# A change to a kernel

A Trainium2 kernel in raw Bass. Each change is traced through the code before it is run; then its result is given, and at the end why.

## The inputs

From the reference program:

~~~python
D_MODEL = 2048
BATCH = 1
SEQ = 256
DEPTH = 1
MIX_WIDTH = D_MODEL
ATT_WIDTH = MIX_WIDTH // 2
HGRN_WIDTH = MIX_WIDTH - ATT_WIDTH
HEAD_DIM = 128
N_ATT_HEADS = ATT_WIDTH // HEAD_DIM
N_KV_GROUPS = 2
HEADS_PER_GROUP = N_ATT_HEADS // N_KV_GROUPS
KV_WIDTH = N_KV_GROUPS * HEAD_DIM
CMP_BLOCK = 32
CMP_STRIDE = 16
SEL_BLOCK = 64
N_SEL = 16
WINDOW = 512
Q_BLOCK = 64
FORCE_BONUS = 1.0e4
ROPE_THETA = 10000.0
HGRN_HEAD_DIM = 128
N_HGRN_HEADS = HGRN_WIDTH // HGRN_HEAD_DIM
HGRN_CHUNK = 64
N_EXPERT_GROUPS = 4
EXPERTS_PER_GROUP = 8
N_EXPERTS = N_EXPERT_GROUPS * EXPERTS_PER_GROUP
EXPERT_TOP_K = 2
D_EXPERT = 512
IN_COLS = ATT_WIDTH + 6 * KV_WIDTH + 3 * N_ATT_HEADS + 4 * HGRN_WIDTH
EPS = 1e-6
kernel_name = 'hybrid_nsa_hgrn2_hmoe_block'
_drawn_inputs = setup_inputs
def setup_inputs(seed: int = 0) -> dict:
    key = jax.random.key(seed)
    ks = jax.random.split(key, 32)
    f32 = jnp.float32
    def nrm(k, shape, scale):
        return jax.random.normal(k, shape, f32) * scale
    L, D = DEPTH, D_MODEL
    offset = jax.random.randint(ks[2], (BATCH, 1), 0, 1024, dtype=jnp.int32)
    return {
        'x': nrm(ks[0], (BATCH, SEQ, D), 1.0),
        'c': nrm(ks[1], (BATCH, D), 1.0),
        'positions': offset + jnp.arange(SEQ, dtype=jnp.int32)[None, :],
        'w_ada': nrm(ks[3], (L, D, 6 * D), 0.5 * D ** -0.5),
        'b_ada': nrm(ks[4], (L, 6 * D), 0.02),
        'g_pre_mix': 1.0 + nrm(ks[5], (L, D), 0.05),
        'g_post_mix': 1.0 + nrm(ks[6], (L, D), 0.05),
        'g_pre_ffn': 1.0 + nrm(ks[7], (L, D), 0.05),
        'g_post_ffn': 1.0 + nrm(ks[8], (L, D), 0.05),
        'w_in': nrm(ks[9], (L, D, IN_COLS), D ** -0.5),
        'w_out': nrm(ks[10], (L, MIX_WIDTH, D), MIX_WIDTH ** -0.5),
        'cmp_pe_k': nrm(ks[11], (L, CMP_BLOCK, HEAD_DIM), 0.02),
        'cmp_w1_k': nrm(ks[12], (L, CMP_BLOCK * HEAD_DIM, HEAD_DIM), (CMP_BLOCK * HEAD_DIM) ** -0.5),
        'cmp_w2_k': nrm(ks[13], (L, HEAD_DIM, HEAD_DIM), HEAD_DIM ** -0.5),
        'cmp_pe_v': nrm(ks[14], (L, CMP_BLOCK, HEAD_DIM), 0.02),
        'cmp_w1_v': nrm(ks[15], (L, CMP_BLOCK * HEAD_DIM, HEAD_DIM), (CMP_BLOCK * HEAD_DIM) ** -0.5),
        'cmp_w2_v': nrm(ks[16], (L, HEAD_DIM, HEAD_DIM), HEAD_DIM ** -0.5),
        'hgrn_lb_logits': nrm(ks[17], (L + 1, HGRN_WIDTH), 0.5),
        'hgrn_g_norm': 1.0 + nrm(ks[18], (L, HGRN_WIDTH), 0.05),
        'w_group': nrm(ks[19], (L, D, N_EXPERT_GROUPS), D ** -0.5),
        'b_group': nrm(ks[20], (L, N_EXPERT_GROUPS), 0.01),
        'w_router': nrm(ks[21], (L, D, N_EXPERTS), D ** -0.5),
        'b_router': nrm(ks[22], (L, N_EXPERTS), 0.01),
        'w_gate': nrm(ks[23], (L, N_EXPERT_GROUPS, EXPERTS_PER_GROUP, D, D_EXPERT), D ** -0.5),
        'w_up': nrm(ks[24], (L, N_EXPERT_GROUPS, EXPERTS_PER_GROUP, D, D_EXPERT), D ** -0.5),
        'w_down': nrm(ks[25], (L, N_EXPERT_GROUPS, EXPERTS_PER_GROUP, D_EXPERT, D), D_EXPERT ** -0.5),
    }
def setup_inputs(seed=0):
    import zlib
    import numpy as np
    out = dict(_drawn_inputs(seed))
    spreads = {}
    factors = {'g_post_ffn': 3.885,
     'cmp_pe_k': 64.0,
     'cmp_pe_v': 8.0,
     'b_group': 3.158,
     'b_router': 6.414}
    for name, (base, spread) in spreads.items():
        noise = np.random.default_rng([zlib.crc32(name.encode()), seed]).standard_normal(out[name].shape)
        drawn = base * np.exp(spread * noise) if base else spread * noise
        out[name] = jnp.asarray(drawn.astype(out[name].dtype))
    for name, factor in factors.items():
        out[name] = (out[name] * factor).astype(out[name].dtype)
    return out
~~~

## The kernel

This version passes the check below. Parts that the changes do not touch are left out, as marked.

~~~python
from contextlib import ExitStack
import numpy as np
import concourse.bass as bass
from concourse import mybir
ALU = mybir.AluOpType
ACT = mybir.ActivationFunctionType
AX = mybir.AxisListType.X
F32 = mybir.dt.float32
I32 = mybir.dt.int32
U32 = mybir.dt.uint32
P = 128
D = 2048
S = 256
TT = S // P
KT = D // P
# ... lines 16 to 20 left out
BLK = 512
NC_CMP = 15
CMP_LEN, CMP_STRIDE = 32, 16
NGRP, EPG = 4, 8
NE = NGRP * EPG
FE = 512
CAP = 64
EPS = 1e-6
SCALE = float(HD) ** -0.5
# ... lines 30 to 33 left out
ADA_BLOCKS = 6 * D // BLK
COL_V_SLC, COL_HQ, COL_HI = 1792, 2584, 4632
# ... lines 36 to 39 left out
ROPE_TILES = [(TKC, 5), (0, 1), (2, 2), (4, 3), (6, 4), (TKS, 7), (TKW, 9)]
# ... lines 41 to 63 left out
BY_ACT = [k0 + i for k0, n in CHUNKS for i in range(n // 2, n)]
HEAD_COL = COL_HQ + 128
C_ID, C_NEG, C_UP, C_LEV, C_CNEG, C_C01, C_IOTA, C_SUM, C_INVF = 0, 128, 256, 384, 576, 608, 640, 704, 864
# ... lines 67 to 72 stand in the diff
    t = np.zeros((P, C_COLS), np.float32)
    r = np.arange(P)
    t[:, C_ID:C_ID + P] = np.eye(P)
# ... lines 76 to 82 left out
    for tt in range(TT):
# ... lines 84 to 111 left out
        self.sem = sem
        self.n = 0
class Lane:
# ... lines 115 to 117 left out
        self.last = None
    def do(self, ins, sig=None):
        sig = sig or self.own
        ins.then_inc(sig.sem, 1)
        sig.n = sig.n + 1
        self.last = (sig, sig.n)
    def settle(self):
        sig, n = self.last
        self.eng.wait_ge(sig.sem, n)
def block_kernel(nc, a, out):
    late_sums = nc.dram_tensor("late_sums", [4 * KT, P], F32, kind="Internal").ap()
    late_rows = nc.dram_tensor("late_rows", [4 * KT, P], F32, kind="Internal").ap()
    with ExitStack() as ctx:
# ... lines 131 to 133 left out
        def sig(name):
            if name in STAGE_OF:
                stages, n = STAGE_OF[name]
                counted = sig(stages)
                assert counted.n == n - 1, name
                return counted
            if name not in sems:
                sems[name] = Signal(ctx.enter_context(nc.semaphore(name)))
            return sems[name]
        def wait(eng, name, n=1):
            if name in STAGE_OF:
                name, n = STAGE_OF[name]
            eng.wait_ge(sig(name).sem, n)
        def inc(ins, name):
            counted = sig(name)
            ins.then_inc(counted.sem, 1)
            counted.n = counted.n + 1
        ring = sb("ring", [P, HB, 8, BLK])
        RX = sb("RX", [P, 4096])
        RH = sb("RH", [P, 4096])
        RT = sb("RT", [P, 32, 256])
        body = sb("body", [P, 5120 + D + 2 * BLK + D])
        RN, RG1, wide, RG0 = body[:, 0:5120], body[:, 5120:7168], body[:, 7168:8192], body[:, 8192:10240]
# ... lines 157 to 163 left out
        st = sb("st", [P, 64])
# ... lines 165 to 169 left out
        cwo = sb("cwo", [P, TT, NE])
        wk = sb("wk", [P, TT, 2])
        flag = sb("flag", [P, 1], I32)
        x_t = RX[:, :].rearrange("p (t d) -> p t d", t=TT)
        hT = RH[:, :].rearrange("p (k t) -> p k t", k=KT)
        ident = cst[:, C_ID:C_ID + P]
# ... lines 176 to 191 left out
        w2 = RG1[:, 1024:1280].rearrange("p (v o) -> p v o", v=2)
        cmph = RG1[:, 1280:1600].rearrange("p (v o) -> p v o", v=2)
        vc4 = RG1[:, 1600:1856].rearrange("p (g o) -> p g o", g=KVG)
        kcT = RG1[:, 1856:1888].rearrange("p (g c) -> p g c", g=KVG)
        row_sum, row_bias, row_gain, row_one = (RG1[:, 1024 + P * n:1024 + P * (n + 1)] for n in range(4))
        gnorm = RG1[:, 0:1024]
# ... lines 198 to 210 left out
        y_square, x2_square = RN[:, 3328:3328 + BLK], RN[:, 0:D]
# ... lines 212 to 217 left out
        ysum = RT[:, KT:2 * KT, :].rearrange("p a b -> p (a b)").rearrange("p (t d) -> p t d", t=TT)
        tokT = RN[:, 0:2048].rearrange("p (k s) -> p k s", k=KT)
        onehot = RN[:, 2048:2304].rearrange("p (t s) -> p t s", t=TT)
# ... lines 221 to 226 stand in the diff
        cw = cst[:, C_NEG:C_NEG + 2 * NE].rearrange("p (t e) -> p t e", t=TT)
        sel_rstd = cst[:, C_NEG + 2 * NE:C_NEG + 4 * NE].rearrange("p (t e) -> p t e", t=TT)
        rstd2 = st[:, 40:42]
# ... lines 230 to 232 left out
        dhid, dsil, dhidT = hid, sil, RN[:, 0:512]
        GB = [4, 5, 6]
        posi = RG0[:, 3 * S:4 * S].bitcast(I32)
# ... lines 236 to 242 stand in the diff
        def in_rows(w):
            return w.rearrange("p (q b) -> p b q", b=KB)
        def landed(eng, name):
            s, n = PLACE[name]
            eng.wait_ge(sig(f"landed{s}").sem, 16 * sum(TRANSFERS[s][0:n + 1]))
        def free(ins, name):
            ins.then_inc(sig(f"freed{PLACE[name][0]}").sem, 1)
# ... lines 250 to 252 left out
        def cols(w, c0, n=BLK):
            v = w.rearrange("(k p) c -> p k c", p=P)
            return [v[:, 0:8, bass.ds(c0, n)], v[:, 8:16, bass.ds(c0, n)]]
# ... lines 256 to 263 left out
        def _(sp):
# ... lines 265 to 274 left out
            def head(c, r):
# ... lines 276 to 280 left out
                for rows, landing in [(range(0, 2), f"landed{s}"), (range(2, 4), f"rest_landed{r}")]:
                    j0, j1 = rows[0], rows[-1] + 1
                    for m in range(2):
                        sp.dma_start(dst[:, j0:j1, m * w:(m + 1) * w],
                                     ada_k[:, 4 * r + j0:4 * r + j1, m * D + k0 * P:m * D + k0 * P + w]).then_inc(sig(landing).sem, 16)
            def first(q, h):
                send(("first", q, h), win_k[:, 4 * q + 2 * h:4 * q + 2 * h + 2, HEAD_COL:HEAD_COL + HEAD_TILES * P])
            def block_half(name, h):
                c0 = {"S0": 0, "S1": 512, "S2": 1024, "S3": 1536, "S4": 2048, "HIa": COL_HI, "HIb": COL_HI + 512,
                      "HGa": COL_HI + 1024, "HGb": COL_HI + 1536}[name]
                send((name, h), win_k[:, 8 * h:8 * h + 8, c0:c0 + BLK])
            def late(n):
                w, r = n // 4, n % 4
                send(("ada", n), ada_k[:, 4 * r:4 * r + 4, 2 * D + 1024 * w:2 * D + 1024 * (w + 1)])
# ... lines 295 to 409 left out
            for e in range(2, NE - 2):
# ... lines 411 to 415 left out
            last_pieces(NE - 1, NE - 2)
            sp.wait_ge(sig("expert_used").sem, (NE - 1) * HB + 3)
            sp.dma_start(RG1[:, :], late_rows[3 * KT:4 * KT, :].rearrange("(o k) p -> o (k p)", o=1).to_broadcast([P, D]))\
                .then_inc(sig("gain2_in").sem, 16)
            wait(sp, "flag_ready")
            over = nc.sync.value_load(flag[0:1, 0:1], min_val=0, max_val=2 * S)
            wait(sp, "expert_used", NE * HB)
            with sp.If(over > 0):
                with sp.Fori(0, NE) as e:
# ... lines 425 to 427 left out
                    for s in range(HB):
                        sp.wait_ge(sig(f"dense_landed{s}").sem, e * 16 + 16)
# ... lines 430 to 437 stand in the diff
        @block.tensor
        def _(pe):
# ... lines 440 to 443 left out
            inc(tr(bank[0][:, 0:P], vrow[:, 0, :], ident), "vectors_T0")
            def transpose_tokens(ready, src, tag):
                wait(pe, ready)
                for m in range(8):
                    if m >= 4:
                        wait(pe, f"{tag}_copied{m % 2}", (m - 4) // 2 + 1)
                    for j in range(4):
                        k, tt = 2 * m + j // 2, j % 2
                        last = tr(bank[1 + m % 4][:, j * P:(j + 1) * P], src[:, tt, k * P:(k + 1) * P], ident)
                    last.then_inc(sig(f"{tag}_T").sem, 1)
            def first_mod(rs):
                for r in rs:
# ... lines 456 to 459 left out
                    for js, m in [(range(4), 0), (range(4), 1)] if r < 3 else [(range(2), 0), (range(2), 1), (range(2, 4), 0), (range(2, 4), 1)]:
                        if js[0] == 2:
                            wait(pe, "rest_landed3", 32)
                        for j in js:
                            last = mm(bank[5 + m][32 * j:32 * j + 32, :], silc[:, 4 * r + j, :], w[:, j, m * BLK:(m + 1) * BLK],
                                      start=r == 0, stop=r == 3, skip_group_check=True)
                    free(last, ("head", 0, r))
            def constant_products(n, first_chunk=False):
                for _ in range(n):
                    mm(bank[0 if first_chunk else 7][:, S + 64:2 * S], ident, cst[:, C_UP:C_UP + 192], start=first_chunk, stop=True,
                       skip_group_check=True)
            def head_columns(c):
# ... lines 472 to 478 left out
                for j in range(2 * n):
                    last = mm(bank[7][:, S + 2 * k0 + j:S + 2 * k0 + j + 1], head_sums[c % 2][:, j * P:(j + 1) * P], ones[:, 0:1], start=c == 0, stop=True,
                              skip_group_check=True)
                last.then_inc(sig("column_sums").sem, 1)
            def late_row(w, out):
                pe.wait_ge(sig("part_ready").sem, 5 + w + 1)
                for j in range(4):
                    last = mm(out[32 * j:32 * j + 32, :], ones[:, 0:32], late_sum[w][:, j * S:(j + 1) * S], start=True, stop=True,
                              skip_group_check=True)
# ... lines 488 to 490 left out
            transpose_tokens("xn_ready", x_t, "x1")
            wait(pe, "vectors1_in", 16 * 4)
            inc(tr(bank[7][:, 0:V_ROWS], vrow[0:V_ROWS, 1, :], ident[0:V_ROWS, 0:V_ROWS]), "vectors_T1")
# ... lines 494 to 499 left out
            for c in range(5):
                k0, nk = CHUNKS[c]
                for k in range(k0, k0 + nk):
                    q, h = k // 4, k % 4 // 2
                    if k in BY_DVE:
                        wait(pe, "h_dve", BY_DVE.index(k) + 1)
                    else:
                        wait(pe, "h_act", BY_ACT.index(k) + 1)
# ... lines 508 to 513 left out
                    for n, t in enumerate(tiles):
# ... lines 515 to 517 left out
                        last = mm(half_, w[:, k % 2, t * P:(t + 1) * P], hT[:, k, :],
                                  start=k == 0 and (t == 0 or t % 2 == 1), stop=k == KT - 1, skip_group_check=True)
# ... lines 520 to 525 left out
            for r in range(4):
                for j in range(4):
                    k = 4 * r + j
                    last = mm(bank[4][32 * j:32 * j + 32, 0:S], wg24[:, k, :], hT[:, k, :], start=r == 0, stop=r == 3,
                              skip_group_check=True)
# ... lines 531 to 582 left out
            def level(n):
# ... lines 584 to 604 left out
                elif s == 32:
                    for h in range(NH):
                        for tt in range(TT):
                            for q in range(2):
                                t0 = tt * P + q * 64
                                last = mm(bank[3][64 * q:64 * q + 32, (tt * NH + h) * 32:(tt * NH + h + 1) * 32],
                                          zh[:, h, t0:t0 + 32], zh[:, h, t0 + 32:t0 + 64], start=True, stop=True,
                                          skip_group_check=True)
# ... lines 613 to 669 left out
            for v in range(2):
                c0, n = (256, 32) if v == 0 else (288, 160)
# ... lines 672 to 685 left out
            def scores(h):
                g = h // 4
                for br, tk in enumerate((TKS, TKW)):
# ... lines 689 to 693 left out
                    for tt in range(TT):
                        c0, n = (0, P) if tt == 0 else (P, 2 * P)
# ... lines 696 to 784 left out
            def keep_clock(n, b=4):
                for _ in range(n):
                    mm(bank[b][:, 0:P], ident, cst[:, C_UP:C_UP + P], start=True, stop=True)
# ... lines 788 to 824 left out
            def logits_summed(tt):
                wait(pe, f"halves_copied{tt}")
                inc(mm(bank[2][:, 64 * tt:64 * tt + 40], halves_T, cst[:, C_TWO:C_TWO + 40], start=True, stop=True,
                       skip_group_check=True), f"logits{tt}")
# ... lines 829 to 836 left out
            for tt in range(TT):
                for m in range(4):
                    wait(pe, "rec_gated", tt * NH + 4 * (m // 2) + 4)
                    for j in range(2):
                        h = 2 * m + j
                        last = tr(bank[OUT_BANKS[2 + tt][m // 2]][:, (m % 2) * 256 + j * P:(m % 2) * 256 + (j + 1) * P],
                                  orec[:, tt, h * P:(h + 1) * P], ident)
# ... lines 844 to 877 left out
            for m in range(3):
                for k in range(4 * m, 4 * m + 4):
                    mm(bank[GB[m]][:, (k % 4) * P:(k % 4 + 1) * P], x_t[:, 0, k * P:(k + 1) * P], onehot[:, 0, :],
                       start=k % 4 == 0, stop=False, skip_group_check=True)
# ... lines 882 to 885 left out
            keep_clock(3, 7)
            logits_summed(1)
            keep_clock(12, 7)
# ... lines 889 to 892 left out
            keep_clock(8, 7)
            def gather_part(n, m):
# ... lines 895 to 898 left out
                for k in range(4 * m, 4 * m + 4):
                    for tt in range(TT):
                        last = mm(bank[GB[m % 3]][:, (k % 4) * P:(k % 4 + 1) * P], x_t[:, tt, k * P:(k + 1) * P],
# ... lines 902 to 904 left out
            for m in range(3):
                for k in range(4 * m, 4 * m + 4):
                    last = mm(bank[GB[m]][:, (k % 4) * P:(k % 4 + 1) * P], x_t[:, 1, k * P:(k + 1) * P], onehot[:, 1, :],
                              start=False, stop=True, skip_group_check=True)
                last.then_inc(sig("gathered").sem, 1)
            def scatter(n, pieces=range(8)):
                if pieces[0] == 0:
                    pe.wait_ge(sig("ohwT_copied").sem, n)
                    pe.wait_ge(sig("rows_copied").sem, n * 4 + 2)
                for i in pieces:
                    if i >= 4:
                        pe.wait_ge(sig("scatter_added").sem, (n - 1) * 8 + (i - 3))
                    tt, c = i // 4, i % 4
                    mm(bank[4 + i % 4][:, :], ohwT[:, tt * P:(tt + 1) * P], rows[:, c * BLK:(c + 1) * BLK],
                       start=True, stop=True).then_inc(sig("scattered").sem, 1)
            def row_blocks(n, q, w, ks=range(8)):
                for i in ks:
                    k = 8 * (n % 2) + i
                    c = CAP * (k % 2)
                    last = mm(bank[n // 2][c:c + CAP, :], tokT[:, k, q * CAP:(q + 1) * CAP], w[:, i, :],
                              start=k < 2, stop=k >= KT - 2, skip_group_check=True)
                if ks[-1] == 7:
                    last.then_inc(sig("expert_used").sem, 1)
            def hidden_T():
# ... lines 929 to 934 stand in the diff
                    if n < 3:
                        pe.wait_ge(sig(f"odd_landed{n}").sem, 16 * (p + 1))
                    else:
                        pe.wait_ge(sig("expert_landed3").sem, 16 * e)
                    row_blocks(n, 1, ODD[n] if n < 3 else ring[:, n, :, :])
                pe.wait_ge(sig("ohw").sem, p + 1)
# ... lines 941 to 950 stand in the diff
                    for k in ks:
                        if b == 0 and k % 2 == 0:
                            pe.wait_ge(sig(f"expert_landed{4 + k // 2}").sem, e * 16 + 16)
                        wdn = ring[:, 4 + k // 2, :, :].rearrange("p (k a) b -> p k (a b)", k=2)[:, k % 2, :]
                        for n in (b, b + 2):
                            last = mm(bank[2 + b][64 * (n // 2):64 * (n // 2) + 64, :], hidT[:, k * CAP:(k + 1) * CAP],
# ... lines 957 to 962 stand in the diff
                    tt, c = i // 4, LAST_COLS[i % 4]
                    if i < 2:
                        pe.wait_ge(sig("last_rows").sem, i + 1)
                    if i == 2:
# ... lines 967 to 981 stand in the diff
                        wait(pe, "over_read")
                    for n in range(4):
# ... lines 984 to 1005 left out
                    if q == 1 and scatter_last:
                        pe.wait_ge(sig("scatter_added").sem, p * 8)
# ... lines 1008 to 1011 left out
                    if q == 1:
                        pe.wait_ge(sig("ohw").sem, p + 1)
                        for tt in range(TT):
                            last = tr(bank[7][:, tt * P:(tt + 1) * P], ohw[:, tt, :], ident)
                        last.then_inc(sig("ohwT").sem, 1)
# ... lines 1017 to 1022 left out
                    pe.wait_ge(sig("rows_copied").sem, e * 2 + 2)
                    pe.wait_ge(sig("hiddenT_copied").sem, e + 1)
                    for k in range(4):
# ... lines 1026 to 1028 left out
                        for n in (0, 2, 1, 3):
                            last = mm(bank[2 + n % 2][64 * (n // 2):64 * (n // 2) + 64, :], hidT[:, k * CAP:(k + 1) * CAP],
                                      wdn[:, n * BLK:(n + 1) * BLK], start=k == 0, stop=k == 3, skip_group_check=True)
                        if k % 2 == 1:
                            last.then_inc(sig("expert_used").sem, 1)
# ... lines 1034 to 1042 stand in the diff
                wait(pe, "gathered_used", 4 * (NE // 2))
                wait(pe, "scatter_added", 8 * (NE // 2 - 1))
                for tt in range(TT):
                    for c in range(4):
# ... lines 1047 to 1050 left out
                        for j in range(4):
                            k = 4 * c + j
                            last = tr(bank[2 + i % 2][:, j * P:(j + 1) * P], x_t[:, tt, k * P:(k + 1) * P], ident)
# ... lines 1054 to 1056 left out
                with pe.Fori(0, NE) as e:
                    pe.wait_ge(sig("dense_here").sem, e + 1)
                    for tt in range(TT):
# ... lines 1060 to 1066 left out
                        for f in range(4):
                            last = tr(bank[2][:, f * P:(f + 1) * P], dhid[:, f:4 * P:4], ident)
# ... lines 1069 to 1072 left out
                                wdn = ring[:, 4 + k // 2, :, :].rearrange("p (k a) b -> p k (a b)", k=2)[:, k % 2, :]
                                last = mm(bank[4 + n][:, :], dhidT[:, k * P:(k + 1) * P], wdn[:, n * BLK:(n + 1) * BLK],
                                          start=k == 0, stop=k == 3)
# ... lines 1076 to 1084 stand in the diff
            do, settle = lane.do, lane.settle
            fn = nc.scalar.activation
            for name, r0 in (("c", V_C), ("b_ada", V_BADA), ("g_pre_mix", V_GPRE1)):
                act.dma_start(vrow[r0:r0 + a[name].shape[0], 0, :], a[name]).then_inc(sig("vectors0_in").sem, 16)
            act.dma_start(cst[:, :], a["consts"]).then_inc(sig("consts_in").sem, 16)
            for tt in range(TT):
                act.dma_start(x_t[:, tt, :], a["x"][tt * P:(tt + 1) * P, :]).then_inc(sig(f"x_in{tt}").sem, 16)
# ... lines 1092 to 1096 left out
            for tt in range(TT):
                wait(act, f"x_in{tt}", 16)
                do(fn(RH[:, tt * D:(tt + 1) * D], x_t[:, tt, :], ACT.Square, accum_out=st[:, tt:tt + 1]), sig("x_squares"))
            wait(act, "x_var")
            do(fn(st[:, 4:6], st[:, 2:4], ACT.Sqrt), sig("x_sd"))
            for m in range(0, 8, 2):
                wait(act, "x1_T", m + 1)
                do(fn(hT[:, 2 * m:2 * m + 2, :], bank[1 + m % 4][:, :], ACT.Copy), sig("x1_copied0"))
            used(act, ("head", 0, 3))
            do(fn(wide[:, 0:BLK], bank[5][:, :], ACT.Copy), sig("shift_row"))
            for c, (k0, nk) in enumerate(CHUNKS):
                wait(act, "column_sums", c + 1)
                do(fn(mod[:, 0:2 * KT].rearrange("p (n k) -> p n k", n=2)[:, :, k0:k0 + nk],
                      bank[7][:, S + 2 * k0:S + 2 * k0 + 2 * nk].rearrange("p (n k) -> p n k", n=2), ACT.Copy), sig("mod_copied"))
                wait(act, f"aff1_{c}")
                for k in range(k0 + nk // 2, k0 + nk):
                    do(fn(hT[:, k, :], hT[:, k, :], ACT.Identity, bias=aff[:, 1, k:k + 1], scale=aff[:, 0, k:k + 1]), sig("h_act"))
                if c == 1:
                    wait(act, "lb_logits")
                    do(fn(lbc[:, 0:2, :], lbc[:, 0:2, :], ACT.Exp), sig("lb_exp"))
                    for half_, sign in ((slice(0, 64), -1.0), (slice(64, P), 1.0)):
                        do(fn(sinT[half_, :], sin_angle[half_, :], ACT.Sin, scale=sign))
# ... lines 1119 to 1133 left out
            def send_row(w, src):
                wait(act, "late_sums", w + 1)
                do(fn(late_sum[w][:, 0:S], src, ACT.Copy), sig("rows_taken"))
                settle()
# ... lines 1138 to 1144 left out
            def take(name, half_, dst):
                if half_ == 0:
                    used(act, (name, 1))
                do(fn(dst, bank[PAIR[name][half_]][:, :], ACT.Copy), sig("block_taken"))
# ... lines 1149 to 1168 left out
            def turn(n):
                c0, taken = ROPE_TILES[n]
# ... lines 1171 to 1194 left out
            def exps(h):
                for br in range(2):
# ... lines 1197 to 1200 left out
                    for tt in range(TT):
                        c0, n = (0, P) if tt == 0 else (P, 2 * P)
                        s0 = 24 + 12 * (h % 2) + 2 * br + tt
                        do(fn(probs[:, h % 2, br, c0:c0 + n], bank[b][:, c0:c0 + n], ACT.Exp, bias=st[:, s0:s0 + 1],
                              scale=SCALE, accum_out=st[:, s0 + 4:s0 + 5]), sig("exps") if tt else None)
# ... lines 1206 to 1214 left out
            for h in range(NH):
# ... lines 1216 to 1221 left out
                if h > 0:
# ... lines 1223 to 1225 left out
                    do(fn(RT[:, TQ + h - 1, :], bank[0][:, 0:S], ACT.Copy), sig("oT_copied"))
                wait(act, "probsT0", h + 1)
                do(fn(probsT[:, h % 2, 0, :], bank[1][:, 0:384], ACT.Copy), sig("probsT_copied0"))
# ... lines 1229 to 1237 left out
            do(fn(RT[:, TQ + NH - 1, :], bank[0][:, 0:S], ACT.Copy), sig("oT_copied"))
            settle()
# ... lines 1240 to 1243 left out
            for tt in range(TT):
                wait(act, "recT", 4 * tt + 2)
                do(fn(RT[:, NH:NH + 4, tt * P:(tt + 1) * P],
                      bank[OUT_BANKS[2 + tt][0]][:, :].rearrange("p (h t) -> p h t", h=4), ACT.Copy), sig("recT_copied"))
            for tt in range(TT):
                wait(act, f"x_again{tt}", 16)
                do(fn(by_rows(x_t[:, tt, :]), in_rows(x_stage), ACT.Copy), sig(f"x_permuted{tt}"))
            do(fn(st[:, 43:44], ones[:, 0:1], ACT.Sqrt))
            def y_squares(n, tt):
# ... lines 1253 to 1257 left out
                settle()
# ... lines 1259 to 1261 left out
            def x2T_copies(tt):
                for c in (0, 1):
                    wait(act, "x2_T", 4 * tt + c + 1)
                    do(fn(x2T[:, 4 * c:4 * c + 4, tt * P:(tt + 1) * P],
                          bank[X2_BANKS[4 * tt + c]][:, :].rearrange("p (k t) -> p k t", k=4), ACT.Copy), sig("x2T_act"))
            def x2_squares(tt):
                wait(act, "x2_ready", 4 * tt + 4)
                wait(act, "router_folded")
                do(fn(x2_square, x_t[:, tt, :], ACT.Square, accum_out=st[:, 4 + tt:5 + tt]), sig(f"x2_squares{tt}"))
# ... lines 1271 to 1293 left out
            act.sem_inc(sig("rows_copied").sem, 1)
            def expert_act(p, q, last=False):
                e = p * 2 + q
                act.wait_ge(sig("expert_used").sem, e * HB + 2)
                fn(sil[0:64, :], bank[0][64:128, :], ACT.Copy).then_inc(sig("gate_half").sem, 1)
                act.wait_ge(sig("gate_sum").sem, e + 1)
                fn(sil[0:64, :], hid[0:64, :], ACT.Silu)
                fn(sil[64:128, :], hid[0:64, :], ACT.Silu).then_inc(sig("silu").sem, 1)
                if q == 1:
                    act.wait_ge(sig("ohwT").sem, p + 1)
                    fn(ohwT, bank[7][:, 0:S], ACT.Copy).then_inc(sig("ohwT_copied").sem, 1)
# ... lines 1305 to 1324 stand in the diff
                        act.wait_ge(sig("dense_gu").sem, e * 2 + (tt + 1))
                        fn(dsil[:, :], bank[0][:, :], ACT.Silu).then_inc(sig("dense_silu").sem, 1)
# ... lines 1327 to 1332 stand in the diff
                c0 = LAST_COLS[i % 4] * BLK
                src = last_bank(i) if i in IN_BANK else ysum[:, i // 4, c0:c0 + BLK]
# ... lines 1335 to 1346 stand in the diff
            inc(nc.gpsimd.memset(ones[:, :], 1.0), "ones_ready")
            inc(nc.gpsimd.memset(wg24[:, :, :], 0.0), "wg_zero")
            for name, r0 in (("lb0", V_LB0), ("lb1", V_LB1), ("cmp_pe_k", V_PEK), ("cmp_pe_v", V_PEV)):
# ... lines 1350 to 1383 left out
            pool.dma_start(RG0[:, :], late_rows[0:KT, :].rearrange("(o k) p -> o (k p)", o=1).to_broadcast([P, D]))\
# ... lines 1385 to 1416 left out
            for i in range(6):
                pool.wait_ge(sig("scatter_added").sem, 8 * (NE // 2 - 1) + i + 1)
# ... lines 1419 to 1428 stand in the diff
            do, settle = lane.do, lane.settle
            v = nc.vector
            ts, tt_op, stt = v.tensor_scalar, v.tensor_tensor, v.scalar_tensor_tensor
            def step(ins, name=None):
                do(ins, sig(name) if name else None)
                settle()
            wait(dve, "vectors_T0")
            do(v.tensor_copy(vec[:, 0, :], bank[0][:, 0:P]), sig("vec_ready0"))
            def head_piece(q, r):
# ... lines 1438 to 1443 left out
                for k in range(4):
# ... lines 1445 to 1447 left out
                    if r == 0 and k == 0:
                        ins = ts(acc_q, w[:, k, :], c, None, ALU.mult)
                    else:
                        ins = stt(acc_q, w[:, k, :], c, acc_q, ALU.mult, ALU.add)
                    if k < 3:
                        step(ins)
                    else:
                        free(ins, ("head", q, r))
# ... lines 1456 to 1458 left out
            def wide_quarter(n):
# ... lines 1460 to 1467 left out
                for k in range(4):
                    c = silv[:, 4 * r + k:4 * r + k + 1]
                    if r == 0 and k == 0:
                        ins = ts(acc_w, w[:, k, :], c, None, ALU.mult)
                    else:
                        ins = stt(acc_w, w[:, k, :], c, acc_w, ALU.mult, ALU.add)
                    if k < 3:
                        step(ins)
                    else:
                        free(ins, ("ada", n))
# ... lines 1478 to 1481 left out
            def first_affine(q):
# ... lines 1483 to 1489 left out
                for kk in range(k0, k0 + nk // 2):
                    do(ts(hT[:, kk, :], hT[:, kk, :], aff[:, 0, kk:kk + 1], aff[:, 1, kk:kk + 1], ALU.mult, ALU.add), sig("h_dve"))
# ... lines 1492 to 1494 left out
            step(ts(angf, angf, cst[:, C_INVF:C_INVF + 1], None, ALU.mult))
            for dst, quarter, shift in ((sin_angle, 0.0, 0.0), (cos_angle, 0.25, float(np.pi / 2))):
                step(ts(turns, angf, float(1.0 / (2 * np.pi)), quarter, ALU.mult, ALU.add))
# ... lines 1498 to 1502 left out
                step(ts(dst, dst, shift, PI_SAFE, ALU.add, ALU.min))
                step(ts(dst, dst, -PI_SAFE, None, ALU.max), "angles" if quarter else None)
            wait(dve, "x_squares", 2)
            step(ts(st[:, 2:4], st[:, 0:2], 1.0 / D, EPS, ALU.mult, ALU.add), "x_var")
            wait(dve, "x_sd")
            step(v.reciprocal(st[:, 6:8], st[:, 4:6]))
            for tt in range(TT):
                do(ts(x_t[:, tt, :], x_t[:, tt, :], st[:, 6 + tt:7 + tt], None, ALU.mult), sig("xn_ready") if tt else None)
# ... lines 1511 to 1574 left out
            def products(n):
# ... lines 1576 to 1586 left out
                elif n == 2:
                    for tt in range(TT):
                        for q in range(2):
                            src = bank[3][64 * q:64 * q + 32, tt * 256:(tt + 1) * 256].rearrange("p (h i) -> p h i", h=NH)
                            c0 = tt * S + 64 * q + 32
                            do(v.tensor_copy(at[64 * q:64 * q + 32, :, c0:c0 + 32], src), sig("products_used") if tt and q else None)
                else:
                    c0 = C_LEV + 32 * (n - 3)
# ... lines 1595 to 1615 left out
            for tt in range(TT):
                for q in range(4):
                    c0 = tt * S + 32 * q
# ... lines 1619 to 1623 left out
            def rope(n):
                c0, taken = ROPE_TILES[n]
# ... lines 1626 to 1683 left out
            def maxima(h):
# ... lines 1685 to 1691 left out
                for br in range(2):
                    b = bank[3 + 2 * (h % 2) + br]
                    for tt in range(TT):
                        c0, n = (0, P) if tt == 0 else (P, 2 * P)
# ... lines 1696 to 1701 left out
            for h in range(NH):
# ... lines 1703 to 1707 left out
                for br in range(2):
                    for tt in range(TT):
                        c0, n = (0, P) if tt == 0 else (P, 2 * P)
# ... lines 1711 to 1794 left out
            def route(tt):
# ... lines 1796 to 1811 left out
                step(ts(oh[:, tt, 0, :], iota[:, 0:NE], num[:, 1:2], None, ALU.is_equal))
                step(stt(sel[:, tt, :], iota[:, 0:NE], num[:, 2:3], oh[:, tt, 0, :], ALU.is_equal, ALU.add), f"chosen{tt}")
                do(ts(sel_rstd[:, tt, :], sel[:, tt, :], rstd2[:, tt:tt + 1], None, ALU.mult))
                do(ts(oh[:, tt, 1, :], iota[:, 0:NE], num[:, 2:3], None, ALU.is_equal))
                do(ts(rt[:, 216 + tt:217 + tt], tg[:, 0:1], -1.0, None, ALU.mult))
# ... lines 1817 to 1829 left out
            def onehot_tile(n, tt):
                for q in range(2):
                    e = (n - 1) * 2 + q
                    last = ts(onehot[:, tt, q * CAP:(q + 1) * CAP], iota, rank[:, tt, bass.ds(e, 1)], sel_rstd[:, tt, bass.ds(e, 1)],
# ... lines 1834 to 1851 left out
            def tokens(n, ms=range(4)):
                for m in ms:
                    dve.wait_ge(sig("gathered").sem, (n - 1) * 4 + (m + 1))
                    for k in range(4 * m, 4 * m + 4):
                        ins = ts(tokT[:, k, :], bank[GB[m % 3]][:, (k % 4) * P:(k % 4 + 1) * P], aff[:, 2, k:k + 1], aff[:, 3, k:k + 1],
                                 ALU.mult, ALU.add)
                    ins.then_inc(sig("gathered_used").sem, 1)
            tokens(1, range(3))
            wait(dve, "route_exp")
            step(v.reciprocal(rt[:, 218:220], rt[:, 218:220]))
            step(ts(rt[:, 222:224], rt[:, 220:222], 1.0, None, ALU.add))
            step(v.reciprocal(rt[:, 222:224], rt[:, 222:224]))
# ... lines 1864 to 1869 left out
            for tt in range(TT):
                step(ts(cw[:, tt, :], oh[:, tt, 0, :], wk[:, tt, 0:1], None, ALU.mult))
                step(stt(cw[:, tt, :], oh[:, tt, 1, :], wk[:, tt, 1:2], cw[:, tt, :], ALU.mult, ALU.add))
            step(stt(cwo[:, :, :], rank[:, :, :], float(CAP), cw, ALU.is_ge, ALU.mult))
            def weighted_onehot(n):
                if not isinstance(n, int) or n > 1:
                    dve.wait_ge(sig("ohwT").sem, n - 1)
                for tt in range(TT):
                    for q in range(2):
                        e = (n - 1) * 2 + q
                        ins = ts(ohw[:, tt, q * CAP:(q + 1) * CAP], iota, rank[:, tt, bass.ds(e, 1)], cw[:, tt, bass.ds(e, 1)],
                                 ALU.is_equal, ALU.mult)
                ins.then_inc(sig("ohw").sem, 1)
            def add_scattered(n, pieces, first=False):
                for i in pieces:
                    dve.wait_ge(sig("scattered").sem, (n - 1) * 8 + (i + 1))
                    w = ysum[:, i // 4, (i % 4) * BLK:(i % 4 + 1) * BLK]
                    ins = v.tensor_copy(w, bank[4 + i % 4][:, :]) if first else tt_op(w, w, bank[4 + i % 4][:, :], ALU.add)
                    ins.then_inc(sig("scatter_added").sem, 1)
            def pair(p, gather_next, scatter_last=True, first=False):
                for q in range(2):
                    e = p * 2 + q
                    if q == 0:
                        weighted_onehot(p + 1)
                    if q == 1 and gather_next:
                        onehot_pair(p + 2)
                    dve.wait_ge(sig("gate_half").sem, e + 1)
                    tt_op(hid[0:64, :], bank[0][0:64, :], sil[0:64, :], ALU.add).then_inc(sig("gate_sum").sem, 1)
# ... lines 1898 to 1904 stand in the diff
                    tt_op(hid[:, :], bank[1][:, :], sil[:, :], ALU.mult).then_inc(sig("hidden").sem, 1)
                    if q == 0 and scatter_last:
                        add_scattered(p, range(6), first)
                    if q == 1 and gather_next:
                        tokens(p + 2, range(3))
                    dve.wait_ge(sig("half_copied").sem, e + 1)
                    parts = [w.rearrange("p (f s) -> p f s", f=4) for w in (hidT, bank[0][:, :], sil[:, 0:4 * CAP])]
                    tt_op(parts[0], parts[1][:, :, 0:CAP], parts[2], ALU.add).then_inc(sig("hiddenT_copied").sem, 1)
                    if q == 0 and scatter_last:
# ... lines 1914 to 1923 stand in the diff
            dve.sem_inc(sig("flag_ready").sem, 1)
            pair(0, True, False)
# ... lines 1926 to 1933 stand in the diff
                for i in range(8):
                    wait(dve, "dense_xT", i + 1)
                    for j in range(4):
                        k = 4 * (i % 4) + j
                        ins = ts(h2T[:, k, (i // 4) * P:(i // 4 + 1) * P], bank[2 + i % 2][:, j * P:(j + 1) * P],
                                 aff[:, 2, k:k + 1], aff[:, 3, k:k + 1], ALU.mult, ALU.add)
                    ins.then_inc(sig("dense_x_copied").sem, 1)
                with dve.Fori(0, NE) as e:
                    for tt in range(TT):
# ... lines 1943 to 1949 left out
                        for n in range(4):
                            w = ysum[:, tt, n * BLK:(n + 1) * BLK]
                            ins = tt_op(w, w, bank[4 + n][:, :], ALU.add)
                        ins.then_inc(sig("dense_added").sem, 1)
                dve.wait_ge(sig("dense_added").sem, 2 * NE)
# ... lines 1955 to 1957 left out
            def last_var(tt):
                dve.wait_ge(sig("ysum_squares").sem, 4 * tt + 4)
                step(v.reduce_sum(st[:, 8 + tt:9 + tt], st[:, 20 + 4 * tt:24 + 4 * tt], AX))
# ... lines 1961 to 1967 stand in the diff
                dve.wait_ge(sig("scattered").sem, 8 * (NE // 2 - 1) + i + 1)
                c0 = LAST_COLS[i % 4] * BLK
                w = ysum[:, i // 4, c0:c0 + BLK]
                total = last_bank(i) if i in IN_BANK else w
                tt_op(total, w, last_bank(i), ALU.add).then_inc(sig("scatter_added").sem, 1)
                if i == 4:
# ... lines 1974 to 1990 stand in the diff
    from concourse.bass_utils import run_bass_kernel_spmd as _run
    lay = {k: np.ascontiguousarray(v) for k, v in inputs.items()}
    arrays = {
# ... lines 1994 to 2004 left out
        "b_router": lay["b_router"].reshape(NE, 1),
        "w_gate": lay["w_gate"].reshape(NE, D, FE),
        "w_up": lay["w_up"].reshape(NE, D, FE),
        "w_down": lay["w_down"].reshape(NE, FE, D),
# ... lines 2009 to 2019 left out
    out = nc.dram_tensor("out_0", (S, D), F32, kind="ExternalOutput").ap()
    block_kernel(nc, aps, out)
    r = _run(nc, [feeds], core_ids=[0])
    return r.results[0]["out_0"].reshape(1, S, D)
~~~

## The check

Each version is built for the chip and then run in the instruction-level simulator with its race detector on. The run must end, and the outputs must be finite and agree with the reference within bounds. A version can fail by a data race, a semaphore race, a deadlock, NaN or inf, wrong values, a read of memory that it has not written, or a refusal by the build. The simulator fills memory that was never written with NaN and refuses most reads of bytes that still belong to an earlier tile.

## Change 1, to the kernel above

~~~diff
--- before.py
+++ after.py
@@ -67,6 +67,8 @@
 C_TWO, C_COLS = 865, 905
 LAST_COLS = (0, 2, 1, 3)
 IN_BANK = (7, 6)
+LAST_BANKS = (6, 7, 2, 3)
+FIRST_BANKS = (4, 5, 0, 1)
 V_C, V_BADA, V_GPRE1 = 0, 16, 112
 V_LB0, V_LB1, V_PEK, V_PEV, V_ROWS = 0, 8, 16, 48, 80
 def constant_table():
@@ -221,6 +223,7 @@
         hid = RN[:, 2304:2816]
         sil = RN[:, 2816:3328]
         hidT = RN[:, 3328:3584]
+        first_diag = hid[:, 0:P]
         ohw = RN[:, 3584:3840].rearrange("p (t s) -> p t s", t=TT)
         ohwT = RN[:, 3840:4096]
         rows = RG0[:, :]
@@ -236,7 +239,7 @@
         sin_angle, cos_angle = RG0[:, 4 * S:5 * S], RG0[:, 5 * S:6 * S]
         bank = [ctx.enter_context(nc.psum_tensor(f"bank{i}", [P, BLK], F32)) for i in range(8)]
         def last_bank(i):
-            return bank[4 + i % 4][:, :]
+            return bank[LAST_BANKS[i % 4]][:, :]
         block = ctx.enter_context(nc.Block())
         def by_rows(w):
             return w.rearrange("p (b q) -> p b q", b=KB)
@@ -430,8 +433,8 @@
                     sp.sem_inc(sig("dense_here").sem, 1)
             with sp.Else():
                 sp.nop()
-            for name, n, tt, c0, c1 in (("out_ready", 1, 0, 0, 1024), ("out_ready", 2, 1, 0, 1024), ("pool_out", 1, 0, 1024, D),
-                                        ("out_ready", 3, 1, 1024, 1536), ("out_ready", 4, 1, 1536, D)):
+            for name, n, tt, c0, c1 in (("first_out", 2, 0, 0, 1024), ("out_ready", 1, 1, 0, 1024), ("out_ready", 2, 1, 1024, 1536),
+                                        ("first_out", 4, 0, 1024, D), ("out_ready", 3, 1, 1536, D)):
                 sp.wait_ge(sig(name).sem, n)
                 sp.dma_start(out[tt * P:(tt + 1) * P, c0:c1], x_t[:, tt, c0:c1]).then_inc(sig("stored").sem, 16)
             sp.wait_ge(sig("stored").sem, 80)
@@ -929,6 +932,12 @@
                 for f in range(4):
                     last = tr(bank[0][:, f * P:(f + 1) * P], hid[:, f:4 * P:4], ident)
                 last.then_inc(sig("hiddenT").sem, 1)
+            def first_rows(c):
+                mm(bank[FIRST_BANKS[c]][:, :], ident, y[:, 0, c * BLK:(c + 1) * BLK], start=True, stop=False, skip_group_check=True)
+            def first_sum(c):
+                pe.wait_ge(sig("gained").sem, LAST_COLS.index(c) + 1)
+                mm(bank[FIRST_BANKS[c]][:, :], first_diag, x_t[:, 0, c * BLK:(c + 1) * BLK], start=False, stop=True,
+                   skip_group_check=True).then_inc(sig("first_summed").sem, 1)
             def last_expert(p):
                 e = 2 * p + 1
                 for n in range(4):
@@ -941,10 +950,13 @@
                 for tt in range(TT):
                     last = tr(bank[7][:, tt * P:(tt + 1) * P], ohw[:, tt, :], ident)
                 last.then_inc(sig("ohwT").sem, 1)
-                keep_clock(2, 5)
+                wait(pe, "y_first")
+                first_rows(0)
+                wait(pe, "flag_ready")
+                over = nc.tensor.value_load(flag[0:1, 0:1], min_val=0, max_val=2 * S)
                 pe.wait_ge(sig("hidden").sem, e + 1)
                 hidden_T()
-                keep_clock(3, 5)
+                first_rows(1)
                 pe.wait_ge(sig("rows_copied").sem, e * 2 + 2)
                 pe.wait_ge(sig("hiddenT_copied").sem, e + 1)
                 for b, ks in ((0, (0, 1)), (1, (0, 1)), (0, (2, 3)), (1, (2, 3))):
@@ -957,6 +969,8 @@
                                       wdn[:, n * BLK:(n + 1) * BLK], start=k == 0, stop=k == 3, skip_group_check=True)
                     if ks[0] == 2:
                         last.then_inc(sig("expert_used").sem, 1)
+                first_rows(2)
+                return over
             def last_scatter(n):
                 pe.wait_ge(sig("ohwT_copied").sem, n)
                 for i in range(8):
@@ -967,15 +981,14 @@
                         pe.wait_ge(sig("rows_copied").sem, n * 4 + 1)
                     if i >= 4:
                         pe.wait_ge(sig("scatter_added").sem, (n - 1) * 8 + (i - 3))
-                    mm(bank[4 + i % 4][:, :], ohwT[:, tt * P:(tt + 1) * P], rows[:, c * BLK:(c + 1) * BLK],
+                    mm(last_bank(i), ohwT[:, tt * P:(tt + 1) * P], rows[:, c * BLK:(c + 1) * BLK],
                        start=True, stop=True).then_inc(sig("scattered").sem, 1)
             def pair(p, gather_next, scatter_last=True):
                 for q in range(2):
                     e = p * 2 + q
                     if q == 1 and not gather_next:
                         pe.wait_ge(sig("scatter_added").sem, p * 8)
-                        last_expert(p)
-                        return
+                        return last_expert(p)
                     ahead = isinstance(p, int) and e == 1
                     first = isinstance(p, int) and e == 0
                     if ahead:
@@ -1034,9 +1047,7 @@
             pair(0, True, False)
             with pe.Fori(1, NE // 2 - 1) as p:
                 pair(p, True)
-            pair(NE // 2 - 1, False)
-            wait(pe, "flag_ready")
-            over = nc.tensor.value_load(flag[0:1, 0:1], min_val=0, max_val=2 * S)
+            over = pair(NE // 2 - 1, False)
             with pe.If(over > 0):
                 pe.wait_ge(sig("last_rows").sem, 2)
                 pe.wait_ge(sig("rows_copied").sem, 2 * NE + 1)
@@ -1076,9 +1087,16 @@
                         last.then_inc(sig("dense_down").sem, 1)
                         pe.wait_ge(sig("dense_added").sem, c + 1)
                     pe.sem_inc(sig("dense_used").sem, 1)
+                for c in range(3):
+                    first_rows(c)
             with pe.Else():
                 pe.nop()
             last_scatter(NE // 2)
+            wait(pe, "first_diag")
+            for c in range(3):
+                first_sum(c)
+            first_rows(3)
+            first_sum(3)
         @block.scalar
         def _(act):
             lane = Lane(act, sig("act_steps"))
@@ -1305,20 +1323,22 @@
                 act.wait_ge(sig("hiddenT").sem, e + 1)
                 fn(sil[:, 0:4 * CAP].rearrange("p (f s) -> p f s", f=4), bank[0][:, :].rearrange("p (f s) -> p f s", f=4)[:, :, CAP:P],
                    ACT.Copy).then_inc(sig("half_copied").sem, 1)
+                if last:
+                    wait(act, "flag_ready")
+                    over = nc.scalar.value_load(flag[0:1, 0:1], min_val=0, max_val=2 * S)
                 act.wait_ge(sig("expert_used").sem, e * HB + (5 if last else 6))
                 for n in range(2):
                     ins = fn(rows[64 * q:64 * q + 64, n * 1024:n * 1024 + BLK], bank[2][64 * n:64 * n + 64, :], ACT.Copy)
                     if last:
                         ins.then_inc(sig("last_rows").sem, 1)
-                if not last:
-                    ins.then_inc(sig("rows_copied").sem, 1)
+                if last:
+                    return over
+                ins.then_inc(sig("rows_copied").sem, 1)
             with act.Fori(0, NE // 2 - 1) as p:
                 for q in range(2):
                     expert_act(p, q)
             expert_act(NE // 2 - 1, 0)
-            expert_act(NE // 2 - 1, 1, True)
-            wait(act, "flag_ready")
-            over = nc.scalar.value_load(flag[0:1, 0:1], min_val=0, max_val=2 * S)
+            over = expert_act(NE // 2 - 1, 1, True)
             with act.If(over > 0):
                 with act.Fori(0, NE) as e:
                     for tt in range(TT):
@@ -1327,6 +1347,9 @@
             with act.Else():
                 act.nop()
             act.nop()
+            def first_out(c):
+                wait(act, "first_summed", c + 1)
+                do(fn(x_t[:, 0, c * BLK:(c + 1) * BLK], bank[FIRST_BANKS[c]][:, :], ACT.Copy), sig("first_out"))
             do(fn(st[:, 12:13], ones[:, 0:1], ACT.Sqrt))
             for i in range(8):
                 act.wait_ge(sig("scatter_added").sem, 8 * (NE // 2 - 1) + i + 1)
@@ -1335,12 +1358,12 @@
                 do(fn(ring[:, 4, :, :].rearrange("p a b -> p (a b)")[:, i * BLK:(i + 1) * BLK], src, ACT.Square,
                       accum_out=st[:, 20 + i:21 + i]), sig("ysum_squares"))
                 if i == 7:
-                    act.wait_ge(sig("gained").sem, 4)
-                    act.wait_ge(sig("first_rstd").sem, 1)
-                    do(fn(x_t[:, 0, 1024:D], x_t[:, 0, 1024:D], ACT.Copy, scale=st[:, 8:9]), sig("first_scaled"))
+                    first_out(0)
                 if i in (4, 7):
                     wait(act, f"ysum_var{i // 6}")
                     do(fn(st[:, 8 + i // 6:9 + i // 6], st[:, 8 + i // 6:9 + i // 6], ACT.Sqrt), sig(f"ysum_sd{i // 6}"))
+            for c in range(1, 4):
+                first_out(c)
         @block.gpsimd
         def _(pool):
             inc(nc.gpsimd.memset(silc[:, :, :], 0.0), "silc_zero")
@@ -1419,10 +1442,6 @@
                 c0 = LAST_COLS[i % 4] * BLK
                 nc.gpsimd.tensor_tensor(x_t[:, i // 4, c0:c0 + BLK], ysum[:, i // 4, c0:c0 + BLK], RG1[:, c0:c0 + BLK], ALU.mult)\
                     .then_inc(sig("gained").sem, 1)
-            pool.wait_ge(sig("first_scaled").sem, 1)
-            for c0 in (1024, 1536):
-                ins = nc.gpsimd.tensor_tensor(x_t[:, 0, c0:c0 + BLK], x_t[:, 0, c0:c0 + BLK], y[:, 0, c0:c0 + BLK], ALU.add)
-            ins.then_inc(sig("pool_out").sem, 1)
         @block.vector
         def _(dve):
             lane = Lane(dve, sig("dve_steps"))
@@ -1898,7 +1917,7 @@
                     if q == 1 and not gather_next:
                         dve.wait_ge(sig("expert_used").sem, e * HB + 2)
                         for tt in range(TT):
-                            do(v.tensor_copy(in_rows(y[:, tt, :]), by_rows(x_t[:, tt, :])))
+                            do(v.tensor_copy(in_rows(y[:, tt, :]), by_rows(x_t[:, tt, :])), None if tt else sig("y_first"))
                         settle()
                     dve.wait_ge(sig("silu").sem, e + 1)
                     dve.wait_ge(sig("expert_used").sem, e * HB + 4)
@@ -1914,10 +1933,14 @@
                         add_scattered(p, range(6, 8), first)
                     if q == 1 and gather_next:
                         tokens(p + 2, range(3, 4))
+                    if q == 1 and not gather_next:
+                        over = nc.vector.value_load(flag[0:1, 0:1], min_val=0, max_val=2 * S)
                     dve.wait_ge(sig("expert_used").sem, e * HB + 6)
                     for n in range(2):
                         ins = v.tensor_copy(rows[64 * q:64 * q + 64, n * 1024 + BLK:(n + 1) * 1024], bank[3][64 * n:64 * n + 64, :])
                     ins.then_inc(sig("rows_copied").sem, 1)
+                if not gather_next:
+                    return over
             wait(dve, "over_sum")
             step(v.tensor_copy(flag[:, :], bank[7][:, 192:193]), "over_read")
             dve.sem_inc(sig("rows_copied").sem, 1)
@@ -1926,8 +1949,7 @@
             pair(1, True, first=True)
             with dve.Fori(2, NE // 2 - 1) as p:
                 pair(p, True)
-            pair(NE // 2 - 1, False)
-            over = nc.vector.value_load(flag[0:1, 0:1], min_val=0, max_val=2 * S)
+            over = pair(NE // 2 - 1, False)
             with dve.If(over > 0):
                 for tt in range(TT):
                     ts(x_t[:, tt, :], x_t[:, tt, :], rstd2[:, tt:tt + 1], None, ALU.mult).then_inc(sig("dense_x").sem, 1)
@@ -1961,7 +1983,7 @@
                 step(ts(st[:, 8 + tt:9 + tt], st[:, 8 + tt:9 + tt], 1.0 / D, EPS, ALU.mult, ALU.add), f"ysum_var{tt}")
             def last_rstd(tt):
                 wait(dve, f"ysum_sd{tt}")
-                step(v.reciprocal(st[:, 8 + tt:9 + tt], st[:, 8 + tt:9 + tt]), "first_rstd" if tt == 0 else None)
+                step(v.reciprocal(st[:, 8 + tt:9 + tt], st[:, 8 + tt:9 + tt]))
             def last_sum(tt, c0, c1):
                 do(stt(x_t[:, tt, c0:c1], x_t[:, tt, c0:c1], st[:, 8 + tt:9 + tt], y[:, tt, c0:c1], ALU.mult, ALU.add), sig("out_ready"))
             for i in range(8):
@@ -1974,17 +1996,16 @@
                     last_var(0)
                 if i == 6:
                     last_rstd(0)
-            dve.wait_ge(sig("gained").sem, 3)
-            last_sum(0, 0, 1024)
+                    do(ts(first_diag, ident, st[:, 8:9], None, ALU.mult), sig("first_diag"))
+            dve.wait_ge(sig("scatter_added").sem, 8 * (NE // 2 - 1) + 7)
+            do(tt_op(x_t[:, 1, BLK:2 * BLK], last_bank(IN_BANK[1]), RG1[:, BLK:2 * BLK], ALU.mult))
             last_var(1)
-            do(tt_op(x_t[:, 1, BLK:2 * BLK], last_bank(IN_BANK[1]), RG1[:, BLK:2 * BLK], ALU.mult))
+            do(tt_op(x_t[:, 1, 3 * BLK:D], last_bank(IN_BANK[0]), RG1[:, 3 * BLK:D], ALU.mult))
             last_rstd(1)
             dve.wait_ge(sig("gained").sem, 5)
             last_sum(1, 0, 1024)
-            do(tt_op(x_t[:, 1, 3 * BLK:D], last_bank(IN_BANK[0]), RG1[:, 3 * BLK:D], ALU.mult))
             dve.wait_ge(sig("gained").sem, 6)
             last_sum(1, 1024, 1536)
-            settle()
             last_sum(1, 1536, D)
 def kernel(**inputs):
     import concourse.bacc as _bacc
~~~

### Trace

1. The diff, in order.
- Constants: `LAST_BANKS = (6, 7, 2, 3)`, `FIRST_BANKS = (4, 5, 0, 1)`.
- `first_diag = hid[:, 0:P]`, which is RN[2304:2432].
- `last_bank(i)` now maps i=0..7 to banks 6,7,2,3,6,7,2,3.
- SP stores: five, now waiting on `first_out` 2 and 4 and `out_ready` 1, 2, 3.
- PE: `first_rows`/`first_sum`. `keep_clock` is gone from `last_expert`, the flag load moves there, and `first_rows` is repeated in the dense branch.
- ACT: the flag load is earlier. `first_out` copies replace the scaling of x_t.
- Pool: the final adds and `pool_out` are gone.
- DVE: `y_first`, an earlier flag load, the `first_diag` product, and a reordered tail in which the RG1 products precede the `gained` waits.

2. Banks 4 and 5 in `last_expert(15)`. Is bank 4 free at `first_rows(0)`? `pair` waits `scatter_added` >= 15*8 = 120 first, so DVE has emptied banks 4 to 7 of the previous scatter. `first_rows(1)` uses bank 5 under the same wait. Closed.

3. Bank 0 for `first_rows(2)`. Bank 0 holds the hidden transposes, read by ACT (`half_copied`) and then DVE (`hiddenT_copied`). PE waits `hiddenT_copied` >= 32 before the down products, and `first_rows(2)` follows them. `first_rows(3)` uses bank 1, last read outside the dense branch by the DVE product that signals `hidden`, for which PE has waited. Closed.

4. Accumulation. `first_rows` has start=True and `first_sum` start=False. Does a matmul with start=True fall between them in banks 4, 5 or 0? The downs use banks 2 and 3, and `last_scatter` uses 6, 7, 2, 3. The dense branch overwrites banks 4, 5 and 0, but ends with `for c in range(3): first_rows(c)` after the `dense_added` waits. The written bits survive up to `first_sum`. Values: ident.T @ y + diag(rstd).T @ x_t = y + rstd*x_t, which is the old result.

5. Scatter banks. i=0 (bank 6) is free after step 2. i=1 (bank 7) held ohwT, covered by `ohwT_copied`. i=2 (bank 2) needs ACT's two reads: i=0 and i=1 wait `last_rows` 1 and 2. i=3 (bank 3) needs DVE's copies. The wait is `rows_copied` 16*4+1 = 65, and the count is 2 initial + 31*2 + 1 = 65. i=4..7 wait `scatter_added` 121..124. Closed.

6. `y_first`. DVE makes the y copies after `expert_used` e*HB+2. PE has already issued its row blocks, up to +4, when it waits `y_first`. The second copy counts on DVE's own semaphore and `settle` covers it. No cycle. `flag_ready` is raised before pair 0, so the early loads are safe and do not block.

7. `first_sum` waits. Pool raises `gained` in the order c = 0,2,1,3 for tt=0. `LAST_COLS.index(c)+1` gives 1, 3, 2, 4 for c = 0..3, so each column block is written. `first_diag` is written after `last_rstd(0)`, whose `step` settles the reciprocal. The last PE read of hid in expert 31 precedes `hiddenT_copied`. Closed.

8. ACT at i=7 waits for `first_summed` 1. That needs PE past `last_scatter`, `gained` 1 and `first_diag`, none of which need ACT's later instructions. `ysum_sd0` was raised at i=4. SP: `first_out` 2 covers columns 0:1024 and 4 covers the rest. The `out_ready` values 1, 2, 3 match the three `last_sum` calls, and 5*16 = 80. No hang.

9. DVE tail, bank 2. The new order is
`dve.wait_ge(sig("scatter_added").sem, 8 * (NE // 2 - 1) + 7)`
`do(tt_op(x_t[:, 1, BLK:2 * BLK], last_bank(IN_BANK[1]), RG1[:, BLK:2 * BLK], ALU.mult))`
`last_var(1)`.
IN_BANK[1] is 6, so this reads bank 2. Who else reads bank 2 then? ACT at i=6 waits `scatter_added` >= 127 and runs Square with `src = last_bank(i) if i in IN_BANK`, which is bank 2 on the same partitions. Does anything make DVE wait for that Square? Before the product DVE has waited for `ysum_squares` 4 (in `last_var(0)`), `ysum_sd0` (raised by ACT at i=4), `scattered` 128 and `scatter_added` 127. None covers the i=6 Square. The wait that does, `ysum_squares` >= 8 in `last_var(1)`, now stands after the product; the old code had it before. `scattered` 128 comes from PE, whose i=7 waits only `scatter_added` 124, so no path runs through ACT. The Trainium skill's PSUM page counts ScalarE read against VectorE read on one bank and quadrant as a collision, and says it is neither arbitrated nor stalled. In time, DVE does the rstd, diag and i=7 add before the product, while ACT may be delayed by its i=5 Square. Overlap is possible, though not certain.

10. The same product, RG1. RG1 is filled by SP's DMA that counts `gain2_in`, issued after `expert_used` 31*HB+3. In the old code DVE waited `gained` >= 3 before reading RG1, and each `gained` follows a Pool read of RG1. Now the first DVE read of RG1 precedes every `gained` wait. Its waits lead back to PE and ACT at i<=4, and no printed line there waits `gain2_in`. The landing is a DMA completion, which its semaphore orders. Lines 1955 to 1957 are left out and could hold such a wait; no printed DVE line has one. On the printed lines, the read of RG1[:, 512:1024] is unordered with the DMA's write.

11. The second product, bank 3 with RG1[:, 1536:]. It follows `last_var(1)`, so ACT's i=7 Square is finished and the bank is clean. The RG1 question stays: `ysum_squares` 8 is raised before `first_out(0)`, so it carries no `gained` order either. The removed `settle()` is replaced by the settles inside `last_rstd(1)`, on the same own counter, so `last_sum(1, 1536, D)` reads a finished product.

12. Legality. Pool touches only SBUF. Each new DVE product has at most one PSUM input, and all matmul outputs are 512 fp32, one bank. Semaphore names: three removed, four added. No refusal is visible.

13. Weighing. The sums, counts and the PE accumulation hold. Two orders were lost by moving the bank 2 product ahead of `last_var(1)` and of the `gained` waits: DVE against ACT in bank 2, and DVE against the gain DMA into RG1. Both are unordered accesses, so the forecast is a data race. The doubt is whether an unseen line waits `gain2_in` and whether the two bank reads are reported.

Verdict before the run: it fails with a data race (chance of passing: 30 in 100).

### Result

The version failed with a data race.

~~~text
PsumBankConflict: PSUM bank conflict (core 0): DVE READ(bank2) and the earlier Activation READ(bank2) both use PSUM bank 2, partitions 0-31, and nothing orders them: the earlier instruction is Activation instruction #414 and engine DVE is only synchronized with Activation instructions through #412.
Prior Instruction I-4143 : ACT Activation wait:S[scatter_added]>=127 out=[dt.float32@ring_set+19456:[[24576, 128], [1, 512]], dt.float32@st_set+26:[[64, 128], [1, 1]]] in=[dt.float32@bank2_set:[[512, 128], [1, 512]], 0, 1, 0] func=ActivationFunctionType.Square  update:S[ysum_squares]++1
Current Instruction I-5967 : DVE TensorTensor wait:S[scatter_added]>=127 out=[dt.float32@RX_set+2560:[[4096, 128], [1, 512]]] in=[dt.float32@bank2_set:[[512, 128], [1, 512]], dt.float32@body_set+5632:[[10240, 128], [1, 512]]] op=AluOpType.mult  update:S[dve_steps]++1
~~~

## Trying a fix

Step 9 found this: DVE I-5967 reads bank2 beside ACT I-4143, the i=6 Square, #414 against #412. A repair needs `ysum_squares` >= 7 before the product. Step 10's RG1 read is likely the same slip; the removed `gained` >= 3 wait mends that.

~~~diff
--- before.py
+++ after.py
@@ -1999,4 +1999,6 @@
                     do(ts(first_diag, ident, st[:, 8:9], None, ALU.mult), sig("first_diag"))
             dve.wait_ge(sig("scatter_added").sem, 8 * (NE // 2 - 1) + 7)
+            dve.wait_ge(sig("ysum_squares").sem, 7)
+            dve.wait_ge(sig("gained").sem, 3)
             do(tt_op(x_t[:, 1, BLK:2 * BLK], last_bank(IN_BANK[1]), RG1[:, BLK:2 * BLK], ALU.mult))
             last_var(1)
~~~

ACT raises `ysum_squares` once per Square, in order, so 7 covers i=6 and bank 2 is quiet before the product. Bank 3's product already follows `ysum_squares` 8 in `last_var(1)`. `gained` 3 follows Pool reads of RG1 and was waited on before. Neither count needs DVE past this point, so no cycle appears. The remaining risk is a second fault hidden in PE's new accumulation or the left-out lines. Chance of passing: 82 in 100.

The patched version passed the check.

The run confirms that the bank 2 fault is gone and that the new waits do not hang; it was not made on a chip. The `ysum_squares` wait cures the fault. The `gained` wait is a guess at left-out lines, was not tested alone and is likely more order than needed: it gives back the product's place ahead of every `gained` wait. Placing the product after `last_var(1)`, as before the change, would cure the bank 2 fault as well, since the count of 8 there covers the i=6 Square.

## Why change 1 failed

The rule is in the Trainium skill's PSUM page: ScalarE and VectorE reads of one bank and quadrant collide, and colliding reads mostly return wrong data, so on a chip an overlap of the two would raise an error and could give wrong values. DVE raises `scatter_added` itself, so of ACT's i=6 Square, waiting for it shows only that it may start. Before the change, `last_var(1)` stood first, and its `ysum_squares` count of 4*1+4 = 8 covered all eight Squares.

The trace in hindsight. Step 9 decided it, and the result confirms its pair of reads.

Step 13 goes too far where it says "Two orders were lost" and "Both are unordered accesses". One was shown, in bank 2. Step 10 tied the RG1 half to "the printed lines", and the order with the gain DMA may come from a left-out one. The message does not name RG1, and the patched version waits for `gained` 3, so neither run tells whether RG1 was unordered.

The deciding counts in step 5 (65, and 121 to 124) and step 9 (127 and 128) hold on recount.

To carry over. When a PSUM access is moved ahead of a wait, list the other engines' accesses to the same bank and quadrants, reads and writes alike, and check that each is ordered with it: either a wait covers its completion, or it starts only after the moved access has finished. A semaphore that the moved access's own engine raises to let the other engine start does not show that the other engine has finished.
